# A change to a kernel

A Trainium2 kernel in Tile. Each change is traced through the code before it is run; then its result is given, and at the end why.

## The inputs

From the reference program:

~~~python
D_MODEL = 1024
BATCH = 1
SEQ = 1024
DEPTH = 1
N_META = 16
BLOCK = 128
FRONT = BLOCK
BR_WIDTH = D_MODEL // 2
N_BRANCH = 4
HG_HEADS = 4
HG_DK = BR_WIDTH // HG_HEADS
SB_HEADS = 8
SB_DH = BR_WIDTH // SB_HEADS
POOL_WINDOWS = (2, 4, 8, 16)
POOL_GROUP = BR_WIDTH // len(POOL_WINDOWS)
CONV_WIDTH = 3
D_FF = 4 * D_MODEL
N_SPLIT = 11
IN_COLS = N_SPLIT * BR_WIDTH + N_BRANCH * D_MODEL
EPS = 1e-6
kernel_name = "hybrid_hgrn2_pool_stickbreak_shortconv"
F32 = jnp.float32
_drawn_inputs = setup_inputs
def setup_inputs(seed: int = 0) -> dict:
    key = jax.random.key(seed)
    ks = jax.random.split(key, 16)
    def nrm(k, shape, fan_in):
        return jax.random.normal(k, shape, F32) * (fan_in ** -0.5)
    def gain(k, shape, s=0.02):
        return 1.0 + s * jax.random.normal(k, shape, F32)
    return {
        "x": jax.random.normal(ks[0], (BATCH, SEQ, D_MODEL), F32),
        "meta_tokens": jax.random.normal(ks[1], (N_META, D_MODEL), F32),
        "lb_logits": 0.5 * jax.random.normal(ks[2], (DEPTH, BR_WIDTH), F32),
        "norm1_g": gain(ks[3], (DEPTH, D_MODEL)),
        "w_in": nrm(ks[4], (DEPTH, D_MODEL, IN_COLS), D_MODEL),
        "hg_norm_g": gain(ks[5], (DEPTH, BR_WIDTH)),
        "pool_w": nrm(ks[6], (DEPTH, len(POOL_WINDOWS), POOL_GROUP, POOL_GROUP), POOL_GROUP),
        "pool_scale": gain(ks[7], (DEPTH, BR_WIDTH), 0.1),
        "conv_w": nrm(ks[8], (DEPTH, CONV_WIDTH, BR_WIDTH), CONV_WIDTH),
        "w_branch": nrm(ks[9], (DEPTH, N_BRANCH, BR_WIDTH, D_MODEL), BR_WIDTH),
        "w_o": nrm(ks[10], (DEPTH, D_MODEL, D_MODEL), D_MODEL),
        "norm2_g": gain(ks[11], (DEPTH, D_MODEL)),
        "w_up": nrm(ks[12], (DEPTH, D_MODEL, D_FF), D_MODEL),
        "w_down": nrm(ks[13], (DEPTH, D_FF, D_MODEL), D_FF),
        "final_norm_g": gain(ks[14], (D_MODEL,)),
    }
def setup_inputs(seed=0):
    import zlib
    import numpy as np
    out = dict(_drawn_inputs(seed))
    spreads = {}
    factors = {'meta_tokens': 2.864,
     'norm1_g': 2.753,
     'hg_norm_g': 64.0,
     'norm2_g': 11.296,
     'final_norm_g': 8.246,
     'pool_scale': 4.47}
    for name, (base, spread) in spreads.items():
        noise = np.random.default_rng([zlib.crc32(name.encode()), seed]).standard_normal(out[name].shape)
        drawn = base * np.exp(spread * noise) if base else spread * noise
        out[name] = __import__('jax').numpy.asarray(drawn.astype(out[name].dtype))
    for name, factor in factors.items():
        out[name] = (out[name] * factor).astype(out[name].dtype)
    return out
~~~

## The kernel

This version passes the check below. Parts that the changes do not touch are left out, as marked.

~~~python
from contextlib import ExitStack
import numpy as np
import concourse.bass as bass
import concourse.tile as tile
from concourse import mybir
from concourse.masks import make_identity
from concourse._compat import with_exitstack
F32 = mybir.dt.float32
F32R = mybir.dt.float32r
BF16 = mybir.dt.bfloat16
U8 = mybir.dt.uint8
AF = mybir.ActivationFunctionType
ALU = mybir.AluOpType
P = 128
D = 1024
KD = D // P
T = 1024
NM = 16
L = T + NM
LP = -(-L // 64) * 64
NB = T // P
BW = 512
HEADS = 4
SBH = 8
DFF = 4096
NF = DFF // P
EPS = 1e-6
WINDOWS = (2, 4, 8, 16)
FILL = 1400
QCH = [(0, 512), (512, 512)]
KCH = [(0, 384), (384, 384), (768, 272)]
CCH = [(0, 384), (384, 384), (768, 258)]
FCH = [(0, 256), (256, 256), (512, 256), (768, 272)]
CT_HQ, CT_HF, CT_HI, CT_HG, CT_PV = 0, 4, 8, 12, 16
CT_SQ, CT_SK, CT_SV, CT_CH, CT_CB, CT_CC, CT_G = 20, 24, 28, 32, 36, 40, 44
V_HG, V_PS, V_CW, V_LB = 0, 4, 8, 20
LEVELS = (1, 2, 4, 8, 16, 32, 64)
@with_exitstack
def hybrid_trunk_kernel(ctx: ExitStack, tc: tile.TileContext, x_tok, metas, vecs, gains, w_in, w_br, w_pool,
                        w_o, w_up, w_dn, lvl_mask, out):
    nc = tc.nc
    def pool(name, bufs=1, side=None, stack=ctx):
        return stack.enter_context(tc.tile_pool(name=name, bufs=bufs, side=side, reuse_waits="tile"))
    const = pool("const")
    wst = pool("wst", 2)
    small = pool("small", 4)
    psum = ctx.enter_context(tc.tile_pool(name="psum", bufs=2, space=bass.MemoryType.PSUM))
    PSUM_BUFS = {"mm": 3, "z": 2, "tr": 2, "av": 1}
    dram = ctx.enter_context(tc.tile_pool(name="dram", bufs=1, space=bass.MemoryType.DRAM))
    serial = [0]
    def nm(s):
        serial[0] += 1
        return f"{s}_{serial[0]}"
    def bank(tag):
        return psum.tile([P, 512], F32, tag=tag, name=nm(tag), bufs=PSUM_BUFS[tag])
    def new(pl, shape, dt, tag, bufs=None):
        return pl.tile(shape, dt, tag=tag, name=nm(tag), **({} if bufs is None else {"bufs": bufs}))
    def split(hi, lo, src, eng=None, heng=None):
        if heng:
            heng.tensor_copy(hi, src)
        else:
            nc.scalar.copy(hi, src)
        (eng or nc.vector).tensor_sub(lo, src, hi.bitcast(F32))
# ... lines 64 to 72 left out
    vec = new(const, [P, 24], F32, "vec")
    def load_w(src, kt=KD, pl=wst, sfx="", eng=None, heng=None):
        raw = new(pl, [P, kt, P], F32, "raw" + sfx)
        nc.sync.dma_start(raw, src)
        hi = new(pl, [P, kt, P], F32R, "hi" + sfx)
        lo = new(pl, [P, kt, P], F32R, "lo" + sfx)
        split(hi, lo, raw, eng, heng)
        return hi, lo
    def mm3(ps, lhs, rhs, first, last):
        lh, ll = lhs
        rh, rl = rhs
        nc.tensor.matmul(ps, lh, rh, start=first, stop=False)
        nc.tensor.matmul(ps, lh, rl, start=False, stop=False)
        nc.tensor.matmul(ps, ll, rh, start=False, stop=last)
    def rstd_of(ssq, n, bias=None):
        rows = ssq.shape[0]
        s = new(small, [P, 3], F32, "st")
        m, w, t = (s[:rows, i:i + 1] for i in range(3))
        bias = eps4[:rows] if bias is None else bias
        nc.scalar.activation(t, ssq, AF.Sqrt, scale=4.0 / n, bias=bias)
        nc.vector.tensor_scalar(m, ssq, -4.0 / n, bias, op0=ALU.mult, op1=ALU.subtract)
        nc.vector.reciprocal(w, t)
        nc.vector.scalar_tensor_tensor(t, w, m, w, op0=ALU.mult, op1=ALU.mult)
        nc.vector.scalar_tensor_tensor(w, t, 3.0, w, op0=ALU.add, op1=ALU.mult)
        return w
    def sum_sq(src, junk):
        s = new(small, [P, 1], F32, "ssq", 6)[:src.shape[0]]
        nc.scalar.activation(junk, src, AF.Square, accum_out=s)
        return s
    def turn_T(h, rows, dst_hi, dst_lo, c0):
        for i in range(2):
            ps = bank(("tr", "z")[i]).rearrange("p (k t) -> p k t", k=4)[:, :, :rows]
            for k in range(4):
                nc.tensor.transpose(ps[:, k, :], h[:, (4 * i + k) * P:(4 * i + k + 1) * P], ident[:rows, :rows])
            sl = (slice(None), slice(4 * i, 4 * i + 4), slice(c0, c0 + rows))
            split(dst_hi[sl], dst_lo[sl], ps)
    br_dram = dram.tile([4, 4, P, T], F32, name="br_dram")
    gate_dram = dram.tile([4, KD, P, T], F32, name="gate_dram")
    x1_dram = dram.tile([NB, P, D], F32, name="x1_dram")
    FS = 4
    act_dram = dram.tile([FS, P, T], F32, name="act_dram")
    sum_dram = dram.tile([(NF - FS) // 2, 4, P, 7, P], F32, name="sum_dram")
# ... lines 115 to 120 left out
    def project_chunk(w, c0, n):
        ps = bank("mm")[:, :n]
        for k in range(KD):
            mm3(ps, (w[0][:, k, :], w[1][:, k, :]), (h_hi[:, k, c0:c0 + n], h_lo[:, k, c0:c0 + n]), k == 0,
                k == KD - 1)
        return ps
    def project(ct, chunks):
        w = load_w(w_in[ct])
        for c0, n in chunks:
            yield c0, n, project_chunk(w, c0, n)
    def project_steps(ct, chunks, put):
        w = load_w(w_in[ct])
        for c0, n in chunks:
            ps = bank("mm")[:, :n]
            for k in range(KD):
                mm3(ps, (w[0][:, k, :], w[1][:, k, :]), (h_hi[:, k, c0:c0 + n], h_lo[:, k, c0:c0 + n]), k == 0,
                    k == KD - 1)
                if k < KD - 1:
                    yield 3 * n
            put(c0, n, ps)
            yield 3 * n
# ... lines 142 to 147 left out
        def put_c(c0, n, ps):
            nc.scalar.copy(c[:, c0:c0 + n], ps)
        def put_h(c0, n, ps):
            nc.vector.tensor_mul(c[:, c0:c0 + n], c[:, c0:c0 + n], ps)
        def put_b(c0, n, ps):
            nc.vector.tensor_mul(y[:, c0:c0 + n], y[:, c0:c0 + n], ps)
# ... lines 154 to 160 left out
    def conv_tile(i):
        for _ in conv_steps(i):
            pass
    with ExitStack() as st:
        pl = pool("attn", 1, None, st)
        VW = (NB + 1) * P
# ... lines 167 to 171 left out
        A, B = slice(0, 64), slice(64, 128)
# ... lines 173 to 175 left out
        def clear():
            for i, t in enumerate(kls):
                nc.gpsimd.memset(t[sides[i % 2][1]].bitcast(F32), 0.0)
            for t in vvs:
                nc.gpsimd.memset(t[:, NB, :].bitcast(F32), 0.0)
        def tokens_load(grp):
            tiles = []
            for b in grp:
                rows = P if b < NB else NM
                xt = new(loc, [P, L], F32, "ab"[b % 2])[:, :D]
                nc.sync.dma_start(xt[:rows], x_tok[b] if b < NB else metas)
                tiles.append((b, rows, xt[:rows]))
            return tiles
        def tokens_norm(tiles):
            h = new(pl, [P, NB + 1, 2 * P], F32, "at_h" if tiles[0][0] % 4 else "at_l").rearrange("p a b -> p (a b)")
            hs = [h[:rows, i * D:(i + 1) * D] for i, (_, rows, _) in enumerate(tiles)]
            for (b, rows, x), hh in zip(tiles, hs):
                if b % 2 and b > 1:
                    nc.gpsimd.tensor_mul(hh, x, g1[:rows])
                    nc.scalar.mul(hh, hh, rstd_of(sum_sq(x, junk[:rows]), D))
                else:
                    y = rstd_of(sum_sq(x, hh), D)
                    nc.vector.scalar_tensor_tensor(hh, x, y, g1[:rows], op0=ALU.mult, op1=ALU.mult)
            return [(b, rows, hh) for (b, rows, _), hh in zip(tiles, hs)]
        def tokens_T(normed):
            for b, rows, hh in normed:
                turn_T(hh, rows, h_hi, h_lo, b * P)
        class Pair:
            def __init__(self, pr):
                self.pr = pr
                self.qs, self.kh = ([new(pl, [P, w], F32R, tag, 4) for _ in range(2)]
                                    for w, tag in ((T, "qs"), (LP, "kh")))
                self.kl = kls[pr % 2 * 2:pr % 2 * 2 + 2]
                self.vt = new(loc, [P, L], F32, "a")
            def put_q(self, c0, n, ps):
                cs = slice(c0, c0 + n)
                for q, (own, oth) in zip(self.qs, sides):
                    nc.scalar.copy(q[own, cs], ps[own])
                    nc.vector.tensor_sub(q[oth, cs], ps[own], q[own, cs].bitcast(F32))
            def put_k(self, c0, n, ps):
                cs = slice(c0, c0 + n)
                for kh, kl, (own, oth) in zip(self.kh, self.kl, sides):
                    nc.scalar.copy(kh[own, cs], ps[own])
                    nc.scalar.copy(kh[oth, cs], ps[own])
                    nc.vector.tensor_sub(kl[own, cs], ps[own], kh[own, cs].bitcast(F32))
            def put_v(self, c0, n, ps):
                nc.scalar.copy(self.vt[:, c0:c0 + n], ps)
            def project(self):
                yield from project_steps(CT_SQ + self.pr, QCH, self.put_q)
                yield from project_steps(CT_SK + self.pr, KCH, self.put_k)
                yield from project_steps(CT_SV + self.pr, KCH, self.put_v)
            def values(self):
                self.vv = vvs
                self.br = new(loc, [P, L], F32, "b")[:, :T]
                for b0 in range(0, NB + 1, 4):
                    nb = min(4, NB + 1 - b0)
                    rows = P if b0 < NB else NM
                    ps = bank("tr").rearrange("p (b c) -> p b c", c=P)[:rows, :nb]
                    for b in range(nb):
# ... lines 235 to 241 left out
        class Step:
            def __init__(self, pair, e, j):
                self.pair, self.e, self.j, self.n = pair, e, j, L - j * P
            def scores(self, i):
                n, e, j, pair = self.n, self.e, self.j, self.pair
                cw = n if n <= 512 else -(-n // (64 * -(-n // 512))) * 64
                sg, kp = self.sg, _ = sig[i % 2], keep[i % 2]
                lhs = pair.qs[e][:, j * P:(j + 1) * P]
                for c0 in range(0, n, cw):
                    w = min(cw, n - c0)
                    z = bank("z")[:, :w]
                    ks = slice(j * P + c0, j * P + c0 + w)
                    nc.tensor.matmul(z, lhs, pair.kh[e][:, ks], start=True, stop=False)
                    nc.tensor.matmul(z, lhs, pair.kl[e][:, ks], start=False, stop=True)
                    w1 = min(w, n - 1 - c0)
                    nc.scalar.activation(kp[:, c0 + 1:c0 + 1 + w1], z[:, :w1], AF.Sigmoid, scale=-0.125)
# ... lines 258 to 266 left out
            def turn(self, at):
                j, jj = self.j, self.j % 2
                per = -(-(NB + 1 - j) // -(-(NB + 1 - j) // 4))
                for b0 in range(0, NB + 1 - j, per):
                    nb = min(per, NB + 1 - j - b0)
                    ps = bank("tr").rearrange("p (b c) -> p b c", c=P)[:, :nb]
                    for b in range(nb):
                        nc.tensor.transpose(ps[:, b, :], self.sg[:, (b0 + b) * P:(b0 + b + 1) * P], ident)
                    dst = (slice(None), slice(j + b0, j + b0 + nb), slice(jj * P, (jj + 1) * P))
                    split(at[0][dst], at[1][dst], ps)
                    yield True
            def combine(self, at):
# ... lines 279 to 282 left out
                for i, b in enumerate(order):
                    w = P if b == 2 * g else 2 * P
                    for a in at:
                        nc.tensor.matmul(av[:, :w], pair.vv[e][:, b, :], a[:, b, :w], start=i == 0 and a is at[0],
# ... lines 287 to 298 left out
        pairs = [Pair(0)]
        wk = load_w(w_in[CT_SK], eng=nc.vector, heng=nc.vector)
        wv = load_w(w_in[CT_SV], eng=nc.gpsimd)
        loads += [tokens_load(g) for g in grps[1:2]]
        clear()
# ... lines 304 to 321 left out
        steps, fill, owed, at, fresh = [], iter(()), 0, None, None
        NS = SBH * NB
        def spend(cols):
            while cols > 0:
                c = next(fill, None)
                if c is None:
                    return 0
                cols -= c
            return cols
        for i in range(NS + 2):
            parts, z, r = [], iter(()), i % (2 * NB)
            if i < NS:
                if r == 0:
# ... lines 335 to 337 left out
                    if i + 2 * NB < NS:
                        pairs.append(Pair(pair.pr + 1))
                        fill = pairs[-1].project()
                    else:
                        fill = conv_steps(0)
                z = steps[i].scores(i)
# ... lines 344 to 360 left out
    def pool_values(gi):
        v = new(loc, [P, L], F32, "a")
        for c0, n, ps in project(CT_PV + gi, KCH):
            nc.scalar.copy(v[:, c0:c0 + n], ps)
        return v
    def pool_diff(p2, gi, v):
        win = WINDOWS[gi]
        cur, step, n = v, 1, L
        while step < win:
            n -= step
            nxt = new(loc, [P, L], F32, "b") if step == 1 else cur
            nc.vector.tensor_add(nxt[:, :n], cur[:, :n], cur[:, step:n + step])
            cur, step = nxt, 2 * step
        nc.vector.scalar_tensor_tensor(v[:, :T], cur[:, :T], 1.0 / win, v[:, :T], op0=ALU.mult,
                                       op1=ALU.subtract)
# ... lines 376 to 378 left out
    def pool_map(p2, gi, u):
        pw = load_w(w_pool[gi], 1, p2, "_pl")
        br = new(p2, [P, T], F32, "br")
        for c0, w in QCH:
            cs = slice(c0, c0 + w)
            ps = bank("z")
            mm3(ps, (pw[0][:, 0, :], pw[1][:, 0, :]), (u[0][:, cs], u[1][:, cs]), True, True)
            nc.scalar.activation(br[:, cs], ps, AF.Copy, scale=vec[:, V_PS + gi:V_PS + gi + 1])
        nc.sync.dma_start(br_dram[1, gi], br)
    with ExitStack() as st:
# ... lines 389 to 406 left out
        def column_sums(ps, w, src, eng):
            sh, sl = new(pl, [P, 512], F32R, "sqh", 2), new(pl, [P, 512], F32R, "sql", 2)
            split(sh, sl, src, eng)
            nc.tensor.matmul(ps, w, sh, start=True, stop=False)
            nc.tensor.matmul(ps, w, sl, start=False, stop=True)
# ... lines 412 to 422 left out
        for hd in range(HEADS):
# ... lines 424 to 441 left out
            def to_tokens(dst, src):
                for b0 in range(0, NB + 1, 4):
                    nb = min(4, NB + 1 - b0)
                    rows = P if b0 < NB else NM
                    ps = bank("tr").rearrange("p (b c) -> p b c", c=P)[:rows, :nb]
                    for b in range(nb):
                        c0 = (b0 + b) * P
                        nc.tensor.transpose(ps[:, b, :], src[:, c0:c0 + rows], ident)
                    nc.scalar.copy(dst[:rows, b0:b0 + nb, :], ps)
# ... lines 451 to 461 left out
            for li, h in enumerate(LEVELS):
                ln = L if h <= 8 else T
                def pairs(a, n=ln):
                    return a[:, :n].rearrange("p (b t j) -> p b t j", t=2, j=h)
# ... lines 466 to 469 left out
                if li == 0:
                    nc.gpsimd.tensor_mul(xv[:, :, 1, :], kv[:, :, 1, :], xv[:, :, 0, :])
                    column_sums(ps, unit, xv[:, :, 1, :], nc.vector)
                else:
                    nc.vector.tensor_mul(xv[:, :, 1, :], kv[:, :, 1, :], pairs(g, T)[:, :, 1, :])
                for c in range(NB if li else 0):
                    xc = x[:, c * P:(c + 1) * P]
                    low = xc.rearrange("p (b t j) -> p b t j", t=2, j=h)[:, :, 0, :]
                    if h < 32:
                        nc.tensor.matmul(ps[:, c * 64:(c + 1) * 64], xc, low, start=True, stop=True)
                    else:
                        for r in range(h, P, 2 * h):
                            nc.tensor.matmul(ps[r:r + h, c * h:(c + 1) * h], xc[:, r:r + h], xc[:, r - h:r],
                                             start=True, stop=True)
                dst = sT.rearrange("p c t -> p (c t)").rearrange("p (b t j) -> p b t j", t=2, j=h)[:, :, 0, :]
                if h < 32:
                    nc.vector.copy_predicated(dst, masks[:, li, :].rearrange("p (b j) -> p b j", j=h),
                                              ps.rearrange("p (b j) -> p b j", j=h))
                else:
                    for r in range(h, P, 2 * h):
                        nc.scalar.copy(sT[r:r + h, :, r - h:r], ps[r:r + h, :NB * h].rearrange("p (c j) -> p c j", j=h))
# ... lines 491 to 499 left out
            S = new(pl, [P, NB, P], F32, "S")
# ... lines 501 to 534 left out
    def strassen_prep(pl, hi, lo, th, tl, k):
        t1, t4, t2, t3 = (new(pl, [P, 512], F32, tag, 2) for tag in ("eh", "el", "eh", "el"))
        (h11, l11), (h12, l12), (h21, l21), (h22, l22) = (
            tuple(a[:, kk, c0:c0 + 512].bitcast(F32) for a in (hi, lo))
            for kk, c0 in ((k, 0), (k, 512), (k + 4, 0), (k + 4, 512)))
        def apart(dst, b, a, spare):
            nc.vector.tensor_sub(dst, b[0], a[0])
            nc.vector.tensor_sub(spare, b[1], a[1])
            nc.vector.tensor_add(dst, dst, spare)
        def less(dst, b, t):
            nc.vector.tensor_sub(dst, b[0], t)
            nc.vector.tensor_add(dst, dst, b[1])
        apart(t1, (h12, l12), (h11, l11), t4)
        split(th[0][:, k, :], tl[0][:, k, :], t1)
        less(t2, (h22, l22), t1)
        split(th[1][:, k, :], tl[1][:, k, :], t2)
        apart(t3, (h22, l22), (h12, l12), t4)
        split(th[2][:, k, :], tl[2][:, k, :], t3)
        less(t4, (h21, l21), t2)
        split(th[3][:, k, :], tl[3][:, k, :], t4)
    def reserve(pl, *tags):
        for tag, n, shape in tags:
            for _ in range(n):
                new(pl, [P, shape], F32, tag, n)
    STRASSEN_TAGS = (("go", 3, T), ("cc", 3, 512), ("sf", 2, D), ("sh", 2, D), ("sl", 2, D), ("eh", 2, 512),
                     ("el", 2, 512))
    def t_blocks(pl):
        t = {}
        for w, i in (("h", 0), ("h", 1), ("h", 2), ("l", 0), ("l", 1), ("l", 2), ("h", 3), ("l", 3)):
            t[w, i] = new(pl, [P, 4, 512], F32R, f"t{w}{i}")
        return [t["h", i] for i in range(4)], [t["l", i] for i in range(4)]
    def strassen_load(pl, src_a, src_b):
# ... lines 567 to 582 left out
        eh, el = new(pl, [P, 4, P], F32R, "eh", 2), new(pl, [P, 4, P], F32R, "el", 2)
        split(eh, el, a22)
        return {1: (ah[:, 0:4], al[:, 0:4]), 2: (ah[:, 4:8], al[:, 4:8]), 3: (s34h[:, 1], s34l[:, 1]), 4: (eh, el),
                5: (s12h[:, 0], s12l[:, 0]), 6: (s12h[:, 1], s12l[:, 1]), 7: (s34h[:, 0], s34l[:, 0])}
    def strassen_run(pl, lhs, hi, lo, th, tl, put, ahead, tail=None):
        def blk(k0, c0):
            return hi[:, k0:k0 + 4, c0:c0 + 512], lo[:, k0:k0 + 4, c0:c0 + 512]
        rhs = {1: blk(0, 0), 2: blk(4, 0), 3: blk(4, 512), 4: (th[3], tl[3]), 5: (th[0], tl[0]), 6: (th[1], tl[1]),
               7: (th[2], tl[2])}
        def prod(ps, i, fresh):
            for k in range(4):
                for n, (x, y) in enumerate(((0, 0), (0, 1), (1, 0))):
                    nc.tensor.matmul(ps, lhs[i][x][:, k, :], rhs[i][y][:, k, :], start=fresh and k == 0 and n == 0,
                                     stop=k == 3 and n == 2, skip_group_check=not fresh)
        def keep_copy(ps):
            c = new(pl, [P, 512], F32, "cc", 3)
            nc.scalar.copy(c, ps)
            return c
        al_, be, ga = bank("mm"), bank("z"), bank("tr")
        prod(al_, 1, True)
        c1 = keep_copy(al_)
        prod(be, 5, True)
        c5 = keep_copy(be)
        nxt = ahead()
        prod(al_, 6, False)
        c2 = keep_copy(al_)
        prod(ga, 2, True)
        put(0, 0, ga, c1)
        prod(al_, 7, False)
        put(1, 1, al_, c5)
        if tail is None:
            prod(be, 3, False)
            put(0, 1, be, c2)
            prod(al_, 4, False)
            put(1, 0, al_, None)
        else:
            c7 = keep_copy(al_)
            de = bank("av")
            prod(de, 4, True)
            put(1, 0, de, c7)
            tail()
            prod(be, 3, False)
            put(0, 1, be, c2)
        return nxt
    tstack = ctx.enter_context(ExitStack())
    tpool = pool("tblk", 1, "right", tstack)
    th, tl = t_blocks(tpool)
    with ExitStack() as st:
        p2 = pool("prep", 1, None, st)
        u = None
        for k in range(4):
            strassen_prep(p2, h_hi, h_lo, th, tl, k)
            if k % 2 == 0:
                conv_tile(1 + k // 2)
            v = pool_values(k)
            if k:
                pool_map(p2, k - 1, u)
            u = pool_diff(p2, k, v)
        for i, _ in enumerate(conv_steps(3)):
            if i == 3 * KD:
                pool_map(p2, 3, u)
    lstack.close()
    with ExitStack() as st:
        p2 = pool("gates", 1, None, st)
        reserve(p2, *STRASSEN_TAGS)
        order = (2, 0, 1, 3)
        parts = {}
        def load_branch_w(i, dt):
            raw = new(p2, [P, 4, P], F32, "cc", 3)
            nc.sync.dma_start(raw, w_br[order[i], dt])
            wb = new(p2, [P, 4, P], F32R, "eh", 2), new(p2, [P, 4, P], F32R, "el", 2)
            split(*wb, raw)
            return wb
        def load_branch(i):
            bh, bl = [], []
            for k in range(4):
                if k == 1:
                    parts[i, 0] = load_branch_w(i, 0)
                raw = new(wst, [P, T], F32, "raw") if i == 0 and k < 2 else new(p2, [P, T], F32, "sf", 2)
                nc.sync.dma_start(raw, br_dram[order[i], k])
                bh.append(new(brp, [P, T], F32R, "b_hi", 6))
                bl.append(new(brp, [P, T], F32R, "b_lo", 6))
                split(bh[k], bl[k], raw)
            parts[i] = bh, bl
        def first_branch():
            nonlocal brp
            tstack.close()
            brp = pool("branch", 1, None, st)
            load_branch(0)
        brp = None
        units = [(n, d0) for n in range(4) for d0 in range(0, KD, 2)]
        def gate_load(u):
            if u < len(units):
                ct = CT_G + units[u][0] * KD + units[u][1]
                return strassen_load(p2, w_in[ct], w_in[ct + 1])
        lhs = gate_load(0)
        for u, (n, d0) in enumerate(units):
            outs = [new(p2, [P, T], F32, "go", 3) for _ in range(2)]
            def put(r, c, ps, add):
                dst = outs[r][:, c * 512:(c + 1) * 512]
                if add is None:
                    nc.scalar.activation(dst, ps, AF.Sigmoid)
                else:
                    nc.vector.tensor_add(dst, ps, add)
                    nc.scalar.activation(dst, dst, AF.Sigmoid)
            lhs = strassen_run(p2, lhs, h_hi, h_lo, th, tl, put, lambda: gate_load(u + 1),
                               first_branch if u == len(units) - 1 else None)
            for r in range(2):
                nc.scalar.dma_start(gate_dram[n, d0 + r], outs[r])
        hstack.close()
        wstack = ctx.enter_context(ExitStack())
        wop = pool("wo_w", 8, "right", wstack)
        mixed = new(pool("mixed", 1, "right", wstack), [P, KD, T], F32, "mixed")
        def load_wo(eh, pl, tag):
            wh, wl = [], []
            for k2 in range(KD // 2):
                raw = new(pl, [P, 2, 512], F32, tag, 2)
                nc.sync.dma_start(raw, w_o[eh, k2])
                for i in range(2):
                    wh.append(new(wop, [P, 512], F32R, "wo_h", 8))
                    wl.append(new(wop, [P, 512], F32R, "wo_l", 8))
                    split(wh[-1], wl[-1], raw[:, i, :])
            return wh, wl
        for i, n in enumerate(order):
            if i:
                load_branch(i)
            bh, bl = parts[i]
            for dt in range(KD):
                wb = load_branch_w(i, dt) if dt else parts[i, 0]
                sg = new(p2, [P, T], F32, "go", 3)
                nc.sync.dma_start(sg, gate_dram[n, dt])
                for c0, w in QCH:
                    cs = slice(c0, c0 + w)
                    pb = bank("mm")
                    for k in range(4):
                        mm3(pb, (wb[0][:, k, :], wb[1][:, k, :]), (bh[k][:, cs], bl[k][:, cs]), k == 0, k == 3)
                    if i == 0:
                        nc.vector.tensor_mul(mixed[:, dt, cs], pb, sg[:, cs])
                    else:
                        nc.vector.tensor_mul(sg[:, cs], pb, sg[:, cs])
                        nc.vector.tensor_add(mixed[:, dt, cs], mixed[:, dt, cs], sg[:, cs])
        wo0 = load_wo(0, p2, "sf")
    h2stack = ctx.enter_context(ExitStack())
    h2 = pool("h2", 1, None, h2stack)
    h2_hi = new(h2, [P, KD, T], F32R, "h2_hi")
    h2_lo = new(h2, [P, KD, T], F32R, "h2_lo")
    with ExitStack() as st:
        x1 = new(pool("x1", 1, None, st), [P, NB, D], F32, "x1")
        pl = pool("wo", 1, None, st)
        g2 = new(pl, [P, D], F32, "g2", 1)
        nc.scalar.dma_start(g2, gains[1])
        for eh in range(2):
            es = slice(eh * 512, (eh + 1) * 512)
            wh, wl = wo0 if eh == 0 else load_wo(1, wst, "raw")
            for b in range(NB):
                mh = new(wst, [P, KD, P], F32R, "hi")
                ml = new(wst, [P, KD, P], F32R, "lo")
                split(mh, ml, mixed[:, :, b * P:(b + 1) * P])
                ps = bank("mm")
                for k in range(KD):
                    mm3(ps, (mh[:, k, :], ml[:, k, :]), (wh[k], wl[k]), k == 0, k == KD - 1)
                xr = new(pl, [P, 512], F32, "xr", 3)
                nc.sync.dma_start(xr, x_tok[b, :, es])
                nc.vector.tensor_add(x1[:, b, es], ps, xr)
                if eh == 1:
                    nc.sync.dma_start(x1_dram[b], x1[:, b, :])
                    h = new(pl, [P, D], F32, "h", 2)
                    y = rstd_of(sum_sq(x1[:, b, :], h), D)
                    nc.vector.scalar_tensor_tensor(h, x1[:, b, :], y, g2, op0=ALU.mult, op1=ALU.mult)
                    if b:
                        turn_T(prev, P, h2_hi, h2_lo, (b - 1) * P)
                    prev = h
        turn_T(prev, P, h2_hi, h2_lo, (NB - 1) * P)
    wstack.close()
    t2stack = ctx.enter_context(ExitStack())
    with ExitStack() as st:
        th, tl = t_blocks(pool("tblk2", 1, "right", t2stack))
        dn = rows = early = None
        def load_rows(src, parts):
            raw = new(wst, [P, D], F32, "raw")
            nc.sync.dma_start(raw, src)
            split(*parts, raw)
            return parts
        def down_rows(f, act_parts, wd_parts):
            return load_rows(act_dram[f], act_parts), load_rows(w_dn[f], wd_parts)
        def pair_of(pl, tags, bufs, shape):
            return tuple(new(pl, shape, F32R, tag, bufs) for tag in tags)
        def first_rows():
            nonlocal dn, rows, early
            t2stack.close()
            dn = pool("down_w", 2, "right")
            wide = [new(dn, [P, 2 * D], F32R, "wide") for _ in range(2)]
            rows = [down_rows(f, pair_of(wst, ("hi", "lo"), 2, [P, D]),
                              tuple(w[:, f * D:(f + 1) * D] for w in wide)) for f in range(2)]
            two = new(dn, [P, 2 * D], F32, "s_raw", 1)
            early = [two[:, :D], two[:, D:], new(dn, [P, D], F32, "s_late", 1), new(wst, [P, D], F32, "raw")]
            for t, src in zip(early, (act_dram[2], w_dn[2], act_dram[3], w_dn[3])):
                nc.sync.dma_start(t, src)
        p2 = pool("up", 1, None, st)
        reserve(p2, ("go", 2, T), *STRASSEN_TAGS[1:])
        def up_load(f):
            if f < NF:
                return strassen_load(p2, w_up[f], w_up[f + 1])
        X1A = 4
        def load_x1(blocks):
            for b in blocks:
                nc.sync.dma_start(x1[:, b, :], x1_dram[b])
        for f in range(FS):
            strassen_prep(p2, h2_hi, h2_lo, th, tl, f)
            w = load_w(w_up[f])
            r = new(p2, [P, T], F32, "go", 2)
            for c0, n in QCH:
                cs = slice(c0, c0 + n)
                ps = bank("mm")
                for k in range(KD):
                    mm3(ps, (w[0][:, k, :], w[1][:, k, :]), (h2_hi[:, k, cs], h2_lo[:, k, cs]), k == 0,
                        k == KD - 1)
                nc.scalar.activation(r[:, cs], ps, AF.Relu)
            nc.scalar.activation(r, r, AF.Square)
            nc.sync.dma_start(act_dram[f], r)
        lhs = up_load(FS)
        for f in range(FS, NF, 2):
            outs = [new(p2, [P, T], F32, "go", 2) for _ in range(2)]
            def put(r, c, ps, add):
                dst = outs[r][:, c * 512:(c + 1) * 512]
                if add is None:
                    nc.scalar.activation(dst, ps, AF.Relu)
                else:
                    nc.vector.tensor_add(dst, ps, add)
                    nc.scalar.activation(dst, dst, AF.Relu)
            lhs = strassen_run(p2, lhs, h2_hi, h2_lo, th, tl, put, lambda: up_load(f + 2),
                               first_rows if f + 2 == NF else None)
            for t in outs:
                nc.scalar.activation(t, t, AF.Square)
            (a11, a21), (a12, a22) = ((t[:, :512], t[:, 512:]) for t in outs)
            sums = new(p2, [P, 3, 512], F32, "sums", 1)
            eng = nc.scalar
            if f + 2 == NF:
                eng = nc.sync
                x1 = new(dn, [P, NB, D], F32, "x1", 1)
                load_x1(range(X1A))
            nc.vector.tensor_sub(sums[:, 1], a11, a21)
            nc.vector.tensor_add(a21, a21, a22)
            nc.vector.tensor_sub(sums[:, 0], a21, a11)
            nc.vector.tensor_sub(sums[:, 2], a12, sums[:, 0])
            dst = sum_dram[(f - FS) // 2].rearrange("m p i t -> p i m t")
            for i, t in enumerate((a11, a21, a12, sums[:, 0], sums[:, 2], sums[:, 1], a22)):
                eng.dma_start(dst[:, i], t.rearrange("p (m t) -> p m t", m=4))
        load_x1(range(X1A, NB))
        st.close()
        h2stack.close()
        dw = pool("down", 4)
        def down_std(rows, tags):
            n = len(rows)
            for b in range(NB):
                bs = slice(b * P, (b + 1) * P)
                for eh in range(2):
                    es = slice(eh * 512, (eh + 1) * 512)
                    ps = bank(tags[(2 * b + eh) % len(tags)])
                    for i, (act, wd) in enumerate(rows):
                        mm3(ps, (act[0][:, bs], act[1][:, bs]), (wd[0][:, es], wd[1][:, es]), i == 0, i == n - 1)
                    nc.vector.tensor_add(x1[:, b, es], x1[:, b, es], ps)
        down_std(rows, ("z", "tr", "mm", "z", "tr", "mm", "mm"))
        act2, wd2 = (pair_of(dw, ("wa", "wa"), 4, [P, 7 * 512]) for _ in range(2))
        rows = [tuple(tuple(t[:, i * D:(i + 1) * D] for t in ab) for ab in (act2, wd2)) for i in range(2)]
        for i, t in enumerate(early):
            split(*rows[i // 2][i % 2], t)
        TI = {1: 0, 2: 1, 3: 2, 5: 3, 6: 4, 7: 5, 4: 6}
        SI = {1: 0, 5: 1, 2: 2, 6: 3, 3: 4, 7: 5, 4: 6}
        def down_w(u):
            h, l = pair_of(dw, (("wb", "wb"), ("wa", "wa"))[u // 2 % 2], 4, [P, 7 * 512])
            f = FS + 2 * u
            w1, w2 = new(wst, [P, D], F32, "raw"), new(wst, [P, D], F32, "raw")
            nc.sync.dma_start(w1, w_dn[f])
            nc.sync.dma_start(w2, w_dn[f + 1])
            b11, b12, b21, b22 = w1[:, :512], w1[:, 512:], w2[:, :512], w2[:, 512:]
            ta = new(wst, [P, D], F32, "hi")
            def put(c0, src):
                sl = (slice(None), slice(c0, c0 + src.shape[1]))
                split(h[sl], l[sl], src)
            nc.gpsimd.tensor_sub(ta[:, :512], b12, b11)
            put(0, b11)
            nc.gpsimd.tensor_sub(ta[:, 512:], b22, ta[:, :512])
            nc.gpsimd.tensor_sub(b12, b22, b12)
            put(512, w2)
            put(1536, ta)
            put(2560, b12)
            nc.gpsimd.tensor_sub(b21, b21, ta[:, 512:])
            put(3072, b21)
            return h, l
        def down_s(c, m):
            raw = new(dn, [P, 2 * D], F32, "s_raw", 1)[:, :14 * P].rearrange("p (u j) -> p u j", u=2)
            nc.sync.dma_start(raw, sum_dram[2 * c:2 * c + 2, m].rearrange("u p i t -> p u (i t)"))
            h, l = new(dw, [P, 2, 5 * P], F32R, "s_hi", 2), new(dn, [P, 2 * D], F32R, "wide")
            l = l[:, :10 * P].rearrange("p (u t) -> p u t", u=2)
            split(h, l, raw[:, :, :5 * P])
            late = new(wst, [P, D], F32R, "lo") if (4 * c + m) % 3 else new(dn, [P, D], F32R, "s_late", 1)
            late = late.rearrange("p (v u t) -> p v u t", v=2, u=2)
            split(late[:, 0], late[:, 1], raw[:, :, 5 * P:])
            return (h, l), (late[:, 0], late[:, 1])
        class Unit:
            def __init__(self, tw, c, m):
                self.tw, self.s, self.m = tw, down_s(c, m), m
                self.al, self.be, self.ga = (bank(t) for t in ("mm", "z", "tr"))
            def acc(self, r, c):
                return x1[:, self.m + 4 * r, c * 512:(c + 1) * 512]
            def prod(self, ps, i, fresh=False):
                for k, (th_, tl_) in enumerate(self.tw):
                    rs, ls = slice(TI[i] * 512, (TI[i] + 1) * 512), slice(SI[i] % 5 * P, (SI[i] % 5 + 1) * P)
                    sh, sl = (t[:, k, ls] for t in self.s[SI[i] // 5])
                    for n, (x, y) in enumerate(((sh, th_), (sh, tl_), (sl, th_))):
                        nc.tensor.matmul(ps, x, y[:, rs], start=fresh and k == 0 and n == 0, stop=k == 1 and n == 2,
                                         skip_group_check=not fresh)
            def one(self):
                self.prod(self.al, 1, True)
                nc.vector.tensor_add(self.ga, self.al, self.acc(0, 0))
                self.prod(self.be, 5, True)
                nc.vector.tensor_add(self.acc(1, 1), self.be, self.acc(1, 1))
            def two(self):
                self.prod(self.al, 7)
                nc.vector.tensor_add(self.acc(1, 1), self.al, self.acc(1, 1))
            def three(self):
                self.prod(self.al, 6)
                nc.vector.tensor_add(self.acc(0, 1), self.al, self.acc(0, 1))
                self.prod(self.ga, 2)
                nc.scalar.copy(self.acc(0, 0), self.ga)
                self.prod(self.be, 3)
                nc.vector.tensor_add(self.acc(0, 1), self.be, self.acc(0, 1))
            def four(self):
                self.prod(self.al, 4)
                nc.vector.tensor_add(self.acc(1, 0), self.al, self.acc(1, 0))
            def end(self, prev):
                de = bank("mm")
                prev.two()
                self.prod(self.al, 1, True)
                nc.vector.tensor_add(self.ga, self.al, self.acc(0, 0))
                prev.four()
                self.prod(self.be, 5, True)
                nc.vector.tensor_add(self.acc(1, 1), self.be, self.acc(1, 1))
                self.prod(self.al, 6)
                nc.vector.tensor_add(self.acc(0, 1), self.al, self.acc(0, 1))
                self.prod(de, 4, True)
                nc.vector.tensor_add(self.acc(1, 0), de, self.acc(1, 0))
                final(prev.m + 4, 0)
                self.prod(self.al, 7)
                for c in range(2):
                    nc.vector.tensor_add(self.acc(1, c), self.al, self.acc(1, c))
                self.prod(self.ga, 2)
                nc.scalar.copy(self.acc(0, 0), self.ga)
                final(self.m + 4, 1)
                self.prod(self.be, 3)
                nc.vector.tensor_add(self.acc(0, 1), self.be, self.acc(0, 1))
                final(self.m, 1)
        NU = (NF - FS) // 2
        down_std(rows, ("z", "tr"))
        fg, outs = None, None
        def final(b, eh):
            es, fs = slice(eh * 512, (eh + 1) * 512), slice((1 - eh) * 512, (2 - eh) * 512)
            o = outs.pop()
            bias = new(small, [P, 1], F32, "bias")
            nc.vector.tensor_scalar(bias, sum_sq(x1[:, b, fs], o[:, fs]), 4.0 / D, 4.0 * EPS, op0=ALU.mult, op1=ALU.add)
            nc.gpsimd.tensor_mul(x1[:, b, fs], x1[:, b, fs], fg[:, fs])
            y = rstd_of(sum_sq(x1[:, b, es], o[:, es]), D, bias)
            nc.scalar.mul(o[:, fs], x1[:, b, fs], y)
            nc.scalar.dma_start(out[b, :, fs], o[:, fs])
            nc.vector.scalar_tensor_tensor(o[:, es], x1[:, b, es], y, fg[:, es], op0=ALU.mult, op1=ALU.mult)
            nc.sync.dma_start(out[b, :, es], o[:, es])
        prev, last = None, NU // 2 - 1
        for c in range(NU // 2):
            tw = [down_w(2 * c), down_w(2 * c + 1)]
            if c == last:
                fg = new(wst, [P, D], F32, "hi")
                nc.sync.dma_start(fg, gains[2])
                wide = [new(dw, [P, 7 * 512], F32, ("wa", "wb")[c % 2]) for _ in range(3)]
                outs = [t[:, i * D:(i + 1) * D] for t in wide for i in range(3)]
            for m in range(4):
                unit = Unit(tw, c, m)
                if c == last and m == 3:
                    unit.end(prev)
                    break
                unit.one()
                if prev:
                    prev.two()
                unit.three()
                if c == last:
                    final(m, 1)
                if prev:
                    prev.four()
                    if c == last and m:
                        final(prev.m + 4, 0)
                prev = unit
def _level_masks():
    m = np.zeros((P, 576), np.float32)
    s = np.arange(P)[:, None]
    for li, h in enumerate(LEVELS):
        t0 = np.arange(64) // h * 2 * h
        m[:, li * 64:(li + 1) * 64] = (s >= t0 + h) & (s < t0 + 2 * h)
    m[:, 448:] = np.eye(P)
    return m
def _layout(i):
    i = {k: np.asarray(v) for k, v in i.items()}
    def rows(w):
        r, c = w.shape
        return np.ascontiguousarray(w.reshape(r // P, P, c // P, P).transpose(2, 1, 0, 3))
    def cols(v):
        return v.reshape(-1, P).T
    vecs = np.concatenate([cols(i["hg_norm_g"][0]), cols(i["pool_scale"][0]),
                           i["conv_w"][0].reshape(3, 4, P).transpose(2, 1, 0).reshape(P, 12),
                           cols(i["lb_logits"][0])], axis=1)
    gains = np.stack([np.broadcast_to(g, (P, D)) for g in (i["norm1_g"][0], i["norm2_g"][0], i["final_norm_g"])])
    return {
        "x_tok": i["x"][0, ::-1].reshape(NB, P, D),
        "metas": i["meta_tokens"][::-1],
        "vecs": vecs,
        "gains": gains,
        "w_in": rows(i["w_in"][0]),
        "w_br": np.stack([rows(w) for w in i["w_branch"][0]]),
        "w_pool": i["pool_w"][0].reshape(4, P, 1, P),
        "w_o": i["w_o"][0].reshape(KD // 2, 2, P, 2, 512).transpose(3, 0, 2, 1, 4),
        "w_up": rows(i["w_up"][0]),
        "w_dn": i["w_down"][0].reshape(NF, P, D),
        "lvl_mask": _level_masks(),
    }
def kernel(**inputs):
# ... lines 1007 to 1012 left out
    for name, a in _layout(inputs).items():
        a = np.ascontiguousarray(a)
        arrays[f"in_{name}_dram"] = a
        args.append(nc.dram_tensor(f"in_{name}_dram", a.shape, _mybir.dt.from_np(a.dtype), kind="ExternalInput").ap())
    args.append(nc.dram_tensor("out_0_dram", (NB, P, D), F32, kind="ExternalOutput").ap())
# ... lines 1018 to 1023 left out
~~~

## The check

Each version is built for the chip and then run in the instruction-level simulator with its race detector on. The run must end, and the outputs must be finite and agree with the reference within bounds. A version can fail by a data race, a semaphore race, a deadlock, NaN or inf, wrong values, a read of memory that it has not written, or a refusal by the build. The simulator fills memory that was never written with NaN and refuses most reads of bytes that still belong to an earlier tile. Tile gives a tile its slot at its first write; tiles of one tag take their slots in the order in which the code first writes them, while other ready work may be reordered; a deadlock over slots is found when the kernel is built. The race detector takes semaphore waits and drains, with what follows from them, as order. Queue order serves between TensorE's matmuls and transposes, except in the row-tile case below; on another engine it does not order a compute instruction's write after an earlier compute instruction's read, whatever the distance. It also counts as data races, when nothing orders them, two engines on one PSUM bank and 32-partition quadrant, reads included; two matmuls from different row tiles of one tiling mode into one bank and quadrant; and two Pool instructions in which different Q7 cores both read or both write the same 16 partitions, the cores being counted from each operand's start partition. A wait on an engine's compute instruction covers its earlier compute instructions. Most reads of SBUF or PSUM bytes last written under another tensor's name are refused, padding included.

## Change 1, to the kernel above

~~~diff
--- before.py
+++ after.py
@@ -787,9 +787,10 @@
         def load_x1(blocks):
             for b in blocks:
                 nc.sync.dma_start(x1[:, b, :], x1_dram[b])
+        w = load_w(w_up[0])
         for f in range(FS):
+            nxt = load_w(w_up[f + 1]) if f + 1 < FS else up_load(FS)
             strassen_prep(p2, h2_hi, h2_lo, th, tl, f)
-            w = load_w(w_up[f])
             r = new(p2, [P, T], F32, "go", 2)
             for c0, n in QCH:
                 cs = slice(c0, c0 + n)
@@ -800,7 +801,8 @@
                 nc.scalar.activation(r[:, cs], ps, AF.Relu)
             nc.scalar.activation(r, r, AF.Square)
             nc.sync.dma_start(act_dram[f], r)
-        lhs = up_load(FS)
+            w = nxt
+        lhs = w
         for f in range(FS, NF, 2):
             outs = [new(p2, [P, T], F32, "go", 2) for _ in range(2)]
             def put(r, c, ps, add):
~~~

### Trace

1. The diff by hunk.
   - Hunk 1 adds `w = load_w(w_up[0])` ahead of the `FS` loop (pool `wst`, tags `raw`, `hi`, `lo`, two slots each). At the top of each trip it adds `nxt = load_w(w_up[f + 1]) if f + 1 < FS else up_load(FS)`, before `strassen_prep`. The load after the prep is removed.
   - Hunk 2 adds `w = nxt` at the end of a trip, and `lhs = w` replaces `lhs = up_load(FS)` after the loop. On the last trip `up_load(4)` therefore runs before `strassen_prep(..., 3)`; it takes tags in `p2`, `eh` and `el` among them.

2. Which weights does each trip multiply by? Trip 0 uses w_up[0] and loads [1]; trip 1 uses [1] and loads [2]; trip 2 uses [2] and loads [3]; trip 3 uses [3] and gets the dict of `strassen_load(p2, w_up[4], w_up[5])`. After trip 3, `w = nxt` makes `lhs` that dict. Indices and types match what `strassen_run` expects.

3. Do the two `wst` slots suffice with one load ahead? Before trip 0's matmuls, `hi` holds w_up[0] and w_up[1]. Trip 1 loads w_up[2], whose `hi` takes the slot of w_up[0]. Its last readers are trip 0's matmuls, written earlier and dependent on nothing from trip 1. Trip 2 loads w_up[3] over w_up[1] after trip 1's matmuls in the same way. `raw` is free after each `split`. This prefetch resolves without a cycle.

4. Does the early `up_load` collide with the prep's scratch? The printed end of `strassen_load` is `eh, el = new(pl, [P, 4, P], F32R, "eh", 2), new(pl, [P, 4, P], F32R, "el", 2)` followed by `split(eh, el, a22)`. `pl` is `p2`, the same pool that `strassen_prep(p2, ...)` gets. The prep makes `t1, t4, t2, t3` with tags `("eh", "el", "eh", "el")` and two slots per tag. Both sizes are 512 words per partition.

5. First writes of tag `eh`, in code order:
   - trips 0 to 2: t1, t2 each time, both finished within the prep;
   - trip 3: the `eh` of `lhs` first, then t1, then t2.
   
   On trips 0 to 2 two slots are exactly enough. On trip 3 the `eh` of `lhs` takes one slot and t1 the other. `less(t2, (h22, l22), t1)` opens with `tensor_sub(t2, b[0], t1)`: it reads t1 while giving t2 its first bytes, so t1 cannot have been released. t2 needs the slot of the `lhs` tile.

6. When is that `lhs` slot released? The tile is in `lhs[4]`, last read by `prod(..., 4, ...)`: `lhs[i][x][:, k, :]` against `rhs[4] = (th[3], tl[3])`, k from 0 to 3. For f = 4 this is `prod(al_, 4, True or False)` in `strassen_run`, where it is the non-fresh call `prod(al_, 4, False)`, since `tail` is None. At k = 3 it reads `th[3][:, 3, :]`, written by `split(th[3][:, k, :], tl[3][:, k, :], t4)` on trip 3. There t4 comes from `less(t4, (h21, l21), t2)`, so it needs t2.
   
   The cycle: t2's first write waits for the slot of `lhs[4]`; the release waits for product 4; product 4 waits for t4, which waits for t2.

7. Could reordering avoid it? The order of first writes in one tag is that of the code, so t1 and t2 cannot overtake the `lhs` tile. The slot is wanted before product 4 on every schedule. Do the earlier `reserve` calls add slots? They name `("eh", 2, 512)`, still two.

8. Tag `el` meets the same shortage. After the `lhs` `el`, t4 is written as the spare of the first `apart`, and t3 is first written while t4 still has later uses. The second slot is again in the hands of `lhs[4][1]`, freed by product 4 only.

9. The remaining tags: the prep uses no `sf`, `sh` or `sl`, so those halves of `lhs` do not meet it. The lines of `strassen_load` that fill them are left out; the printed `eh`/`el` lines already decide the case. The previous lookahead inside `strassen_run` differs: there `ahead()` adds a second `eh` beside the old one, two in total, with no prep in between.

10. Weighing: the w_up prefetch is sound. The first fault is the slot cycle on `eh` in trip 3, with `el` behind it, and it depends on no timing. The forecast is that the build finds a deadlock before anything is simulated.

Verdict before the run: it deadlocks (chance of passing: 3 in 100).

### Result

The version deadlocked.

~~~text
DeadlockException: Deadlock detected!
Tile el_1821_11937 (needed by I-11947, InstTensorTensor from kernel.py::541) is waiting for a slot of tag 'el' of pool 'up' (bufs=2); all of that tag's slots are held by el_1817_11931, el_1819_11935.
Tile eh_1820_11936 (needed by I-11943, InstTensorTensor from kernel.py::545) is waiting for a slot of tag 'eh' of pool 'up' (bufs=2); all of that tag's slots are held by eh_1816_11930, eh_1818_11934.
Tile sh_1838_12056 (needed by I-12058, InstTensorCopy from kernel.py::62) is waiting for a slot of tag 'sh' of pool 'up' (bufs=2); all of that tag's slots are held by sh_1812_11920, sh_1814_11926.
Tile raw_1854_12188 (needed by I-12189, InstDMACopy from kernel.py::570) is waiting for a slot of tag 'raw' of pool 'wst' (bufs=2); all of that tag's slots are held by raw_1833_12046, raw_1853_12186.
If the tiles on a line above must be live at the same time, raise bufs= for their tag or give some of them another tag.
  line 1020, in kernel: with _tile.TileContext(nc) as tc:
~~~

## Trying a fix

Steps 5, 6 and 8 found it. `eh_1816` and `el_1817` are the `lhs` tiles, `eh_1818` and `el_1819` are t1 and t4, and `eh_1820` and `el_1821` are the waiting t2 and t3. The `sh_1838` and `raw_1854` lines follow. The repair must write the `lhs` tiles after the last prep.

~~~diff
--- before.py
+++ after.py
@@ -790,6 +790,8 @@
         w = load_w(w_up[0])
         for f in range(FS):
-            nxt = load_w(w_up[f + 1]) if f + 1 < FS else up_load(FS)
+            nxt = load_w(w_up[f + 1]) if f + 1 < FS else None
             strassen_prep(p2, h2_hi, h2_lo, th, tl, f)
+            if nxt is None:
+                nxt = up_load(FS)
             r = new(p2, [P, T], F32, "go", 2)
             for c0, n in QCH:
~~~

Every prep again finds both `eh` and both `el` slots free of `lhs`, and the `lhs` tiles reuse scratch whose readers are all inside the prep. The one-ahead loads stay, and `up_load(FS)` still precedes the last trip's matmuls. No tag or slot is added. Left-out lines of `strassen_load` likely take `wst` slots too, but those are freed by work that does not need `lhs`. The build should pass. Chance of passing: 91 in 100.

The patched version passed the check.

The run confirms that the patched version builds and passes; it was not run on a chip. The patch cures the fault for the check and keeps the `w_up` loads one trip ahead. It gives up only starting `up_load(FS)` before the last prep. "The repair must write" is too strong: the message also offers more `bufs=` or another tag, untested for space. The forecast's `wst` remark was marked as likely, since it concerns left-out lines.

## Why change 1 failed

The message gives the first half of the rule: a further tile of a tag cannot be first written while all of the tag's slots are held. The printed code gives the second half: the build stops when none of those slots can be released before that tile is written. The original kernel was protected by `lhs = up_load(FS)` after the loop, where no later prep needs a slot that the `lhs` tiles hold.

On a chip. The build stops while the instructions are being ordered, so no program exists and nothing reaches a chip.

The trace in hindsight. Steps 5 and 6 decide the case and hold; the message names the holders and the waiting tile that they give. Step 8's shortage on `el` has its own line there. Step 3's view that the `w_up` prefetch is sound is supported by the patched version, which keeps it. Step 9 noted the unprinted lines of `strassen_load` and did not rest on them. The `sh` and `raw` waits were not foreseen, but they likely follow from the same cycle, and neither showed in the patched version.

To carry over. When a load is moved ahead of a helper that draws scratch from the same pool, count the first writes per tag up to the load's last reader. If the helper needs more slots of a tag at one time than the load leaves it, and that reader needs the helper's result, the build finds a cycle.
